# A change to a kernel

A Trainium2 kernel in Tile. Each change is traced through the code before it is run; then its result is given, and at the end why.

## The inputs

From the reference program:

~~~python
D_MODEL = 2048
BATCH = 1
SEQ = 256
DEPTH = 2
N_MIXERS = 2
N_MLA_LAYERS = (DEPTH + 1) // 2
N_SSM_LAYERS = DEPTH // 2
D_FF = 4 * D_MODEL
RMS_EPS = 1e-6
MLA_HEADS = 16
QK_NOPE_DIM = 128
QK_ROPE_DIM = 64
QK_HEAD_DIM = QK_NOPE_DIM + QK_ROPE_DIM
V_HEAD_DIM = 128
Q_LORA_RANK = 512
KV_LORA_RANK = 512
MLA_IN_DIM = Q_LORA_RANK + KV_LORA_RANK + QK_ROPE_DIM
ROPE_THETA = 10000.0
Q_BLOCK = 128
SSM_EXPAND = 2
SSM_D_INNER = SSM_EXPAND * D_MODEL
SSM_HEAD_DIM = 64
SSM_HEADS = SSM_D_INNER // SSM_HEAD_DIM
SSM_GROUPS = 8
SSM_HEADS_PER_GROUP = SSM_HEADS // SSM_GROUPS
SSM_STATE = 128
SSM_CONV_WIDTH = 4
SSM_CHUNK = 256
SSM_CONV_DIM = SSM_D_INNER + 2 * SSM_GROUPS * SSM_STATE
SSM_IN_DIM = SSM_D_INNER + SSM_CONV_DIM + SSM_HEADS
kernel_name = "hybrid_mla_mamba2_sqrelu_trunk"
~~~

The reference program's inputs, by name, type and shape:

~~~text
x: float32 [1, 256, 2048]
positions: int32 [1, 256]
mix_norm_g: float32 [2, 2048]
mlp_norm_g: float32 [2, 2048]
mlp_w_in: float32 [2, 2048, 8192]
mlp_w_out: float32 [2, 8192, 2048]
mla_w_in: float32 [1, 2048, 1088]
mla_q_norm_g: float32 [1, 512]
mla_w_uq: float32 [1, 512, 3072]
mla_kv_norm_g: float32 [1, 512]
mla_w_ukv: float32 [1, 512, 4096]
mla_qk_norm_q: float32 [1, 192]
mla_qk_norm_k: float32 [1, 192]
mla_w_o: float32 [1, 2048, 2048]
ssm_w_in: float32 [1, 2048, 10304]
ssm_conv_w: float32 [1, 4, 6144]
ssm_conv_b: float32 [1, 6144]
ssm_dt_bias: float32 [1, 64]
ssm_a_log: float32 [1, 64]
ssm_d: float32 [1, 64]
ssm_norm_g: float32 [1, 4096]
ssm_w_out: float32 [1, 4096, 2048]
~~~

## The kernel

This version passes the check below. Parts that the changes do not touch are left out, as marked.

~~~python
import math
from contextlib import ExitStack
import numpy as np
import concourse.bacc as bacc
import concourse.bass as bass
import concourse.tile as tile
from concourse import bass_utils, mybir
F32 = mybir.dt.float32
F32R = mybir.dt.float32r
I32 = mybir.dt.int32
AF = mybir.ActivationFunctionType
ALU = mybir.AluOpType
AX = mybir.AxisListType
PSUM = bass.MemoryType.PSUM
P = 128
S = 256
D = 2048
FF = 8192
EPS = 1e-6
HEADS = 16
UNITS = 8
HD = 192
GROUPS = 8
SCALE = HD ** -0.5
NEG = -1.0e30
LEAST = -3.0e38
MAGIC = 12582912.0
C_ID, C_G0, C_GQ, C_GK, C_MQ, C_TRI, C_SEL = 0, 128, 144, 336, 528, 656, 784
C_INV, C_DTB, C_ALOG, C_CW, C_CB, C_DSK, C_END = 848, 880, 944, 1008, 1200, 1248, 1312
def inv_two_pi_parts():
    from fractions import Fraction
    pi = Fraction(3141592653589793238462643383279502884197169399375105820974944592307816406286, 10 ** 75)
    rest, parts = 1 / (2 * pi), []
    for _ in range(5):
        e = math.floor(math.log2(float(rest)))
        step = Fraction(2) ** (e - 11)
        part = (rest / step).__floor__() * step
        parts.append(float(part))
        rest -= part
    return parts
class Unit:
    def __init__(self, key, nk, n, loads, make):
        self.key, self.nk, self.n, self.loads, self.make = key, nk, n, loads, make
class Load:
    def __init__(self, pool, src):
        self.pool, self.src, self.tile = pool, src, None
class Flow:
    def __init__(self, nc, pools, seq, ahead):
        self.nc, self.pools, self.ahead = nc, pools, ahead
        self.units = [u for entry in seq for u in entry(self)]
        self.loaded, self.done, self.at = 0, 0, 0
        self.split = {}
    def fetch(self, ld, cuts=None, beside=None):
        n = ld.src.shape[-1]
        ld.tile = self.pools[ld.pool].tile([P, 1024], F32, tag=ld.pool, name=f"w{ld.pool}{self.loaded}")
        for o, z in cuts or ((0, n),):
            if cuts:
                beside()
            self.nc.sync.dma_start(ld.tile[:, o:z], ld.src[:, o:z])
    def load(self, upto, cuts=None, beside=None):
        while self.loaded < min(upto, len(self.units)):
            for ld in self.units[self.loaded].loads:
                self.fetch(ld, cuts, beside)
            self.loaded += 1
    def halves(self, raw, n, step=None):
        nc = self.nc
        h = self.pools["wh"].tile([P, 1024], F32R, tag="wh", name=f"wh{self.done}")
        lo = self.pools["wl"].tile([P, 1024], F32R, tag="wl", name=f"wl{self.done}")
        for o in range(0, n, step or n):
            v = slice(o, o + (step or n))
            self.last = nc.scalar.activation(h[:, v], raw[:, v], AF.Copy)
            nc.vector.tensor_tensor(lo[:, v], raw[:, v], h[:, v].bitcast(F32), ALU.subtract)
        return h, lo
    def narrow_halves(self, raw):
        nc = self.nc
        out = []
        for q, p in enumerate(("wh", "wl")):
            t = self.pools[p].tile([P, 1024], F32R, tag=p, name=f"{p}{self.done}")
            v = t.rearrange("p (k r n) -> p k r n", r=2, n=64)
            w = raw.rearrange("p (k n) -> p k n", n=64)[:, 8 * q:8 * q + 8]
            nc.scalar.activation(v[:, :, 0], w, AF.Copy)
            nc.vector.tensor_tensor(v[:, :, 1], w, v[:, :, 0].bitcast(F32), ALU.subtract)
            out.append(t)
        return out
    def convert(self, upto):
        while self.done < min(upto, len(self.units)):
            self.load(self.done + 1)
            self.split[self.done] = self.units[self.done].make()
            self.done += 1
    def next(self, key):
        j, u = self.at, self.units[self.at]
        assert u.key == key, (u.key, key)
        self.load(j + 1 + self.ahead[0])
        self.convert(j + 1 + self.ahead[1])
        self.at += 1
        return u, self.split.pop(j)
    def more(self, key):
        return self.at < len(self.units) and self.units[self.at].key == key
    def piece(self, key):
        while True:
            u, (h, lo) = self.next(key)
            n = u.nk * u.n
            end = not self.more(key)
            yield (u.nk, h[:, :n].rearrange("p (k n) -> p k n", k=u.nk),
                   lo[:, :n].rearrange("p (k n) -> p k n", k=u.nk), end)
            if end:
                return
def classical(key, src, nk=4, n=512):
    def units(flow):
        out = []
        if n == 64:
            ld = Load("raw", src)
            return [Unit(key, nk, n, [ld], lambda: flow.narrow_halves(ld.tile))]
        for k in range(0, nk, 2):
            ld = Load("raw", src[:, k * n:(k + 2) * n])
            first = key == ("ain", "c", 0)
            out.append(Unit(key, 2, n, [ld], lambda ld=ld, f=first: flow.halves(ld.tile, 2 * n, 512 if f else None)))
        return out
    return units
def part(key, src):
    def units(flow):
        ld = Load("raw", src)
        return [Unit(key, 2, 512, [ld], lambda: flow.halves(ld.tile, 1024))]
    return units
def seven(layer, p, src):
    state = {}
    def quarter(d, i, j):
        return src[2 * i + d // 2, 2 * p + j][:, (d % 2) * 1024:(d % 2) * 1024 + 1024]
    def unit(flow, name, d):
# ... lines 130 to 133 left out
        def make():
# ... lines 135 to 145 left out
                out = halves("b11")
                nc.gpsimd.dma_start(st["b11"].tile, quarter(d, 1, 0), accum_op=ALU.add)
                return out
            return halves({"M1": "b11", "N4": "b11", "N5": "b12"}.get(name, name))
        def load(k, pool, q):
            st[k] = Load(pool, quarter(d, *q))
            return st[k]
        loads = {"M1": lambda: [load("b11", "rx", (0, 0))],
                 "N7": lambda: [load("b12", B12, (0, 1)), load("b22", "raw", (1, 1))],
                 "M2": lambda: [load("M2", "raw", (1, 0))], "N3": lambda: [load("N3", "raw", (1, 1))]}
        return Unit(("s", layer, p, name, d), 2, 512, loads.get(name, list)(), make)
    return unit
class Trunk:
    def __init__(self, tc, ctx, d, out):
        self.tc, self.nc, self.d, self.out = tc, tc.nc, d, out
        nc = self.nc
        pool = lambda name, bufs, **kw: ctx.enter_context(tc.tile_pool(name=name, bufs=bufs, **kw))
        self.c = pool("const", 1)
        self.st = pool("stat", 24)
        self.res = pool("res", 1)
        self.xtp = pool("xt", 8)
        self.k4 = pool("k4", 8)
        self.s2 = pool("s2", 8)
        self.gb = pool("gb", 2)
        self.wp = {"raw": pool("raw", 6), "wh": pool("wh", 4), "wl": pool("wl", 4)}
        self.queue, self.pump = [], None
        self.nsm = 0
        self.uid = 0
    def name(self, s):
        self.uid += 1
        return f"{s}_{self.uid}"
    def banks(self, ctx, *sizes):
        pools = [ctx.enter_context(self.tc.tile_pool(name=name, bufs=n, space=PSUM, reuse_waits="tile"))
                 for name, n in zip(("acc", "sm", "yp"), sizes)]
        self.acc, self.sm, self.yp = pools + pools[-1:] * (3 - len(pools))
    def ps(self, pool, name):
        return pool.tile([P, 512], F32, tag=pool.name, name=self.name(name))
    def later(self, n, fn):
        self.queue.append([n, fn])
    def tick(self):
        ready = []
        for e in self.queue:
            e[0] -= 1
        ready = [e for e in self.queue if e[0] < 0]
        self.queue = [e for e in self.queue if e[0] >= 0]
        for e in ready:
            e[1]()
        if self.pump:
            self.pump()
    def drain(self):
        while self.queue:
            self.tick()
    def stat(self, n):
        return self.st.tile([P, 16], F32, tag="st", name=self.name("st"))[:, :n]
    def scratch(self):
        return self.s2.tile([P, 512], F32, tag="s2", name=self.name("s2"))
    def acc_tile(self):
        return self.ps(self.acc, "acc")
    def bank(self, wide=True):
        if wide == "acc":
            return self.acc_tile()
        self.nsm += 1
        if wide and self.nsm % 2:
            return self.ps(self.yp, "yp")
        return self.ps(self.sm, "sm")
    def ktile(self, pool, dt=F32R):
        return pool.tile([P, 4, 256], dt, tag=pool.name, name=self.name(pool.name))
    def rsqrt(self, ssq, n, width, eps=EPS, scale=None):
        nc = self.nc
        r = self.stat(n)
        if width:
            ssq, v = self.stat(n), ssq
            nc.gpsimd.tensor_scalar(ssq, v, 1.0 / width, eps, ALU.mult, ALU.add)
        nc.gpsimd.tensor_tensor(r, ssq, self.mhalf[:, :n], ALU.pow)
        return r
    def square_sum(self, src, acc, scale=1.0):
        n = src.shape[-1]
        junk = self.scratch()
        self.nc.scalar.activation(junk[:, :n], src, AF.Square, scale=scale, accum_out=acc)
    def split_out(self, h, lo, src):
        self.nc.scalar.activation(h, src, AF.Copy)
        self.nc.vector.tensor_tensor(lo, src, h.bitcast(F32), ALU.subtract)
    def transposes(self, src, h, lo, t, wide=True):
        sl = slice(t * P, (t + 1) * P)
        self.transposed(src, h[:, :, sl], lo[:, :, sl], wide)
    def transposed(self, src, h, lo, wide=True):
        b = self.bank(wide)
        for j in range(4):
            self.nc.tensor.transpose(b[:, j * P:(j + 1) * P], src[:, j * P:(j + 1) * P], self.ident)
        self.split_out(h, lo, b.rearrange("p (k n) -> p k n", k=4))
    def block(self, keys, lhs, n=512, accs=None, first=True, last=True, mid=()):
        nc = self.nc
        if accs is None:
            accs = [self.acc_tile() for _ in range(2)]
        kt = 0
        for ik, key in enumerate(keys):
            for nk, wh, wl, end in self.flow.piece(key):
                en = last and ik == len(keys) - 1 and end
                for q in range(nk):
                    for t in range(2):
                        ah, al = lhs(kt + q, t)
                        nc.tensor.matmul(accs[t][:, :n], ah, wh[:, q, :], start=first and kt + q == 0, stop=False)
                        nc.tensor.matmul(accs[t][:, :n], al, wh[:, q, :], start=False, stop=False)
                for q in range(nk):
                    for t in range(2):
                        nc.tensor.matmul(accs[t][:, :n], lhs(kt + q, t)[0], wl[:, q, :], start=False, stop=en and q == nk - 1)
                kt += nk
                if not end:
                    for fn in mid:
                        fn()
            self.tick()
        return accs
    def products(self, accs, key, lhs, kt, first, last):
        nc = self.nc
        u, (h, lo) = self.flow.next(key)
        for q in range(2):
            k = 2 * kt + q
            wh, wl = h[:, q * 512:(q + 1) * 512], lo[:, q * 512:(q + 1) * 512]
            for t, b in enumerate(accs):
                ah, al = lhs(k, t)
                nc.tensor.matmul(b, ah, wh, start=first and q == 0, stop=False)
                nc.tensor.matmul(b, ah, wl, start=False, stop=False)
                nc.tensor.matmul(b, al, wh, start=False, stop=last and q == 1)
    def narrow_block(self, key, tiles, then, lag=1):
        nc = self.nc
        w = [t.rearrange("p (k n) -> p k n", n=P) for t in self.flow.next(key)[1]]
        acc = self.bank(False)
# ... lines 273 to 278 left out
        def fold():
            b = self.bank(False)
            for t in range(2):
                nc.tensor.matmul(b[:, t * 64:(t + 1) * 64], s[:, t * P:(t + 1) * P], self.cst[:, C_SEL:C_SEL + 64],
                                 start=True, stop=True)
            then(b)
        self.later(lag, fold)
        self.tick()
    def from_tiles(self, tiles, off=0):
        def lhs(kt, t):
            h, lo = tiles[(kt + off) // 4]
            sl = slice(t * P, (t + 1) * P)
            return h[:, (kt + off) % 4, sl], lo[:, (kt + off) % 4, sl]
        return lhs
    def boundary_begin(self, gain, by_tile=False):
        self.nx = {} if by_tile else [None] * 4
        self.by_tile = by_tile
        self.nx_ssq = self.stat(8)
        self.nx_gain = gain
    def gain_tile(self, src):
        t = self.gb.tile([P, 512], F32, tag="gb", name=self.name("gb"))
        self.nc.sync.dma_start(t, src)
        return t
    def finalize(self, nb, accs, wide=True):
        nc = self.nc
        g = self.gain_tile(self.nx_gain[nb])
# ... lines 305 to 321 left out
    def boundary_end(self):
        self.xT = self.nx
        self.set_rstd(self.nx_ssq)
    def set_rstd(self, ssq):
        tot = self.stat(2)
        self.nc.vector.tensor_reduce(tot, ssq.rearrange("p (t n) -> p t n", t=2), AX.X, ALU.add)
        r = self.rsqrt(tot, 2, D)
        keep = self.rs_pool[self.phase % 2]
        self.phase += 1
        self.nc.gpsimd.tensor_copy(keep[:, 0:2], r)
        self.nc.gpsimd.tensor_scalar(keep[:, 2:4], r, 0.5, None, ALU.mult)
        self.rs = [keep[:, t:t + 1] for t in range(2)]
        self.rsh = [keep[:, 2 + t:3 + t] for t in range(2)]
    def add_residual(self, nb, accs):
        for t in range(2):
            x = self.x[t][nb]
            self.nc.vector.tensor_tensor(x, accs[t], x, ALU.add)
    def start(self, seq):
        nc, d = self.nc, self.d
        self.flow = Flow(nc, self.wp, seq, (6, 3))
        cst = self.c.tile([P, C_END], F32, name="cst")
        self.cst = cst
        self.ident = cst[:, C_ID:C_ID + P]
        self.mhalf = self.c.tile([P, 16], F32, name="mhalf")
        warm = self.s2.tile([P, 512], F32R, tag="s2", name="warm")
        nc.vector.memset(warm.bitcast(F32), 1.0)
        bank = self.ps(self.sm, "warmed")
        for _ in range(WARM):
            nc.tensor.matmul(bank, warm[:, :P], warm, start=True, stop=True)
        nc.gpsimd.memset(self.mhalf, -0.5)
        nc.scalar.dma_start(cst[:, C_G0:C_GQ], d["cst"][:, C_G0:C_GQ])
        nc.scalar.activation(self.stat(1), self.mhalf[:, :1], AF.Copy)
        raws = [self.ktile(self.k4, F32) for _ in range(4)]
        parts = [(0, slice(k, k + 1)) for k in range(4)] + [(1, slice(0, 2)), (1, slice(2, 4)), (2, slice(0, 4)), (3, slice(0, 4))]
        def some_x():
            j, k = parts.pop(0)
            nc.sync.dma_start(raws[j][:, k], d["xT"][j][:, k])
        self.flow.load(2, ((0, 512), (512, 1024)), some_x)
        for u in range(3, 7):
            some_x()
            self.flow.load(u)
        self.pos = self.c.tile([P, 2], I32, name="pos")
        self.x = [[self.res.tile([P, 512], F32, name=f"x{t}{n}") for n in range(4)] for t in range(2)]
        self.rs_pool = [self.c.tile([P, 4], F32, name=f"rs{i}") for i in range(2)]
        self.phase = 0
        self.xT = [(self.ktile(self.xtp), self.ktile(self.xtp)) for _ in range(4)]
        def split_x(j, ks):
            h, lo = self.xT[j]
            for k in ks:
                g = cst[:, C_G0 + 4 * j + k:C_G0 + 4 * j + k + 1]
                if (j, k) == (0, 0):
                    nc.vector.tensor_scalar(h[:, k], raws[j][:, k], g, None, ALU.mult)
                else:
                    nc.scalar.activation(h[:, k], raws[j][:, k], AF.Copy, scale=g)
                nc.vector.scalar_tensor_tensor(lo[:, k], raws[j][:, k], g, h[:, k].bitcast(F32), ALU.mult, ALU.subtract)
        split_x(0, (0,))
        self.flow.convert(1)
        split_x(0, (1, 2))
        self.flow.convert(2)
        split_x(0, (3,))
        self.flow.load(7)
        nc.sync.dma_start(cst[:, :C_G0], d["cst"][:, :C_G0])
        nc.sync.dma_start(cst[:, C_GQ:], d["cst"][:, C_GQ:])
        nc.sync.dma_start(self.pos, d["pos"])
        split_x(1, range(4))
        ssq = self.stat(8)
        self.later(0, lambda: split_x(2, range(4)))
        self.later(1, lambda: split_x(3, range(4)))
        def stats(n):
            for t in range(2):
                nc.sync.dma_start(self.x[t][n], d["x"][t * P:(t + 1) * P, n * 512:(n + 1) * 512])
                self.square_sum(self.x[t][n], ssq[:, t * 4 + n:t * 4 + n + 1])
            if n == 3:
                self.set_rstd(ssq)
        for n, at in enumerate(X_AT):
            self.later(at, lambda n=n: stats(n))
    def mlp(self, layer, gain):
        with ExitStack() as ctx:
            self.banks(ctx, 4, 2, 2)
            mp = ctx.enter_context(self.tc.tile_pool(name="mlp", bufs=1, reuse_waits="tile"))
            for name, n in (("rx", 4), ("ry", 1)):
                self.flow.pools[name] = ctx.enter_context(self.tc.tile_pool(name=name, bufs=n, reuse_waits="tile"))
            self.flow.ahead = (4, 3)
            self.mlp_body(mp, layer, gain)
    def combinations(self, mp, xa):
        nc = self.nc
        f, S = {}, {}
        def whole(i, t):
            pool = "rx" if len(f) < 3 else "ry"
            f[i, t] = self.flow.pools[pool].tile([P, 1024], F32, tag=pool, name=self.name("xf"))
            h, lo = (v.rearrange("p k n -> p (k n)").bitcast(F32) for v in xa[i, t])
            nc.vector.tensor_tensor(f[i, t], h, lo, ALU.add)
            return f[i, t]
        def put(name, src, pool):
            S[name] = [(self.ktile(self.xtp).rearrange("p a b -> p (a b)") if pool is None else
                        pool.tile([P, 1024], F32R, name=self.name("s" + name))).rearrange("p (k n) -> p k n", n=P)
                       for _ in range(2)]
            self.split_out(*[v.rearrange("p k n -> p (k n)") for v in S[name]], src)
        def less(out, a, b):
            nc.vector.tensor_tensor(out, a, b, ALU.subtract)
            return out
        def one():
            a21, a11 = whole(0, 1), whole(0, 0)
            a22 = whole(1, 1)
            less(a22, a21, a22)
            put("N5", a22, mp)
            f["s1"] = a22
        def two():
            put("N7", less(f[0, 1], f[0, 1], f[0, 0]), mp)
            put("N6", less(f[0, 0], f[0, 0], f["s1"]), mp)
            a12 = whole(1, 0)
            less(a12, a12, f[0, 0])
        def three():
            put("N3", f[1, 0], None)
        return S, (one, two, three)
    def mlp_body(self, mp, layer, gain):
# ... lines 438 to 440 left out
        def hidden(r, pp, j, t):
            nc.scalar.activation(r, r, AF.Square)
            if (pp, j) not in us:
                us[pp, j] = (self.ktile(self.k4), self.ktile(self.k4))
            h, lo = us[pp, j]
            return lambda wide: self.transposes(r, h, lo, t, wide)
        def relu(src, t):
            r = self.scratch()
            nc.scalar.activation(r, src, AF.Relu, scale=rs[t])
            return r
        def lhs_x(kt, t):
            return [v[:, kt % 8] for v in xa[kt // 8, t]]
        def lhs_u(pp):
            return self.from_tiles([us[pp, 0], us[pp, 1]])
        S, steps = self.combinations(mp, xa)
        S["M1"], S["N4"], S["M2"] = xa[0, 0], xa[1, 1], xa[1, 0]
        out, bank, v, count = {}, {}, {}, {}
        due = []
        at = [0.0, 0.0]
        def when(us, fn):
            due.append((at[0] + us, fn))
        def move(us):
            at[0] += us
            for e in [e for e in due if e[0] <= at[0]]:
                due.remove(e)
                e[1]()
        def turn(r, p, j, t, us):
            fn = hidden(r, p, j, t)
            at[1] = max(at[0] + us, at[1] + TR_GAP)
            due.append((at[1], lambda: fn(False)))
        def pair_of_banks(pool):
            return [pool.tile([P, 512], F32, tag=pool.name, name=self.name(pool.name)) for _ in range(2)]
        sub = lambda o, a, b: nc.vector.tensor_tensor(o, a, b, ALU.subtract)
        plus = lambda o, a, b: nc.vector.tensor_tensor(o, a, b, ALU.add)
        def relu_in_place(r, t):
            nc.scalar.activation(r, r, AF.Relu, scale=rs[t])
            return r
# ... lines 478 to 505 left out
        for tok in tokens:
            key = (tok[0], layer) + tok[1:]
            if tok[0] == "s":
# ... lines 509 to 512 left out
                if count.setdefault(name, 0) % 4 == 0:
                    pool = self.sm if name == "N7" else self.acc
                    bank[name] = pool.tile([P, 512], F32, tag=pool.name, name=self.name("st"))
# ... lines 516 to 534 left out
            else:
                _, p, nb, o = tok
                if o == 0:
                    out[nb] = pair_of_banks(self.yp)
                self.products(out[nb], key, lhs_u(p), o, o == 0, o == 3)
                if o == 3:
# ... lines 541 to 546 left out
        for nb in range(4):
            keys = [("mo", layer, 7, nb, q) for q in range(2)]
            if gain is None and nb == 3:
                self.last_block(keys, lhs_u(7))
                break
            accs = self.block(keys, lhs_u(7))
            if gain is not None:
                self.finalize(nb, accs)
# ... lines 555 to 557 left out
        if gain is not None:
            self.boundary_end()
    def result(self, t, nb, cols, acc):
        x = self.x[t][nb][:, cols]
        self.nc.vector.tensor_tensor(x, acc[:, cols], x, ALU.add)
        self.nc.sync.dma_start(self.out[t * P:(t + 1) * P, nb * 512 + cols.start:nb * 512 + cols.stop], x)
    def last_block(self, keys, lhs):
        units = [(wh, wl) for key in keys for nk, wh, wl, end in self.flow.piece(key)]
        for t, cols in ((0, slice(0, 512)), (1, slice(0, 256)), (1, slice(256, 512))):
            acc = self.acc_tile()
            for i, (wh, wl) in enumerate(units):
                for q in range(2):
                    ah, al = lhs(2 * i + q, t)
                    for a, w in ((ah, wh), (al, wh), (ah, wl)):
                        self.nc.tensor.matmul(acc[:, cols], a, w[:, q, cols], start=i + q == 0 and w is wh and a is ah,
                                              stop=i == len(units) - 1 and q == 1 and w is wl)
            self.result(t, 3, cols, acc)
    def rope_tables(self, mp):
        nc = self.nc
        self.cc = mp.tile([P, 4, 64], F32, name="cc")
        self.ss = mp.tile([P, 4, 64], F32, name="ss")
        posf = self.stat(2)
        nc.vector.tensor_copy(posf, self.pos)
        ang = mp.tile([P, 2, 2, 32], F32, name="ang")
        inv = self.cst[:, C_INV:C_INV + 32]
        raw = mp.tile([P, 2, 32], F32, name="angr")
        for t in range(2):
            nc.vector.tensor_scalar(raw[:, t], inv, posf[:, t:t + 1], None, ALU.mult)
        hi = mp.tile([P, 2, 32], F32R, name="angh")
# ... lines 587 to 590 left out
        tot = mp.tile([P, 128], F32, name="angs")
        pr = mp.tile([P, 128], F32, name="angp")
        rd = mp.tile([P, 128], F32, name="angq")
        def fraction(v, c=MAGIC):
            nc.vector.tensor_scalar(rd, v, c, c, ALU.add, ALU.subtract)
            nc.vector.tensor_tensor(v, v, rd, ALU.subtract)
# ... lines 597 to 613 left out
    def rope_trig(self, mp, f, pr):
        nc = self.nc
        sn = pr[:, 0:64]
        cs = pr[:, 64:128]
        with self.tc.issue_after(self.flow.last.ins):
            nc.scalar.activation(sn, f, AF.Sin, scale=2 * math.pi)
            nc.scalar.activation(cs, f, AF.Sin, scale=math.pi)
        nc.vector.tensor_tensor(cs, cs, cs, ALU.mult)
        nc.vector.tensor_scalar(cs, cs, -2.0, 1.0, ALU.mult, ALU.add)
        sn3 = sn.rearrange("p (t f) -> p t f", t=2)
        cs3 = cs.rearrange("p (t f) -> p t f", t=2)
        for h in range(2):
            cv = self.cc.rearrange("p (t h) f -> p t h f", t=2)[:, :, h, :]
            sv = self.ss.rearrange("p (t h) f -> p t h f", t=2)[:, :, h, :]
            nc.gpsimd.tensor_copy(cv[:, :, 0:32], cs3)
            nc.gpsimd.tensor_copy(cv[:, :, 32:64], cs3)
            nc.gpsimd.tensor_copy(sv[:, :, 32:64], sn3)
            nc.gpsimd.tensor_scalar(sv[:, :, 0:32], sn3, -1.0, None, ALU.mult)
    def rope(self, mp, x, eng=None):
        nc = self.nc
        m = x.shape[2]
        cc, ss = (v.rearrange("p (t h) f -> p t h f", t=2)[:, :, 0:m] for v in (self.cc, self.ss))
        a = mp.tile([P, 4, 64], F32, tag="ropea", name=self.name("ra"), bufs=1).rearrange("p (t h) f -> p t h f", t=2)[:, :, 0:m]
        b = mp.tile([P, 4, 64], F32, tag="ropeb", name=self.name("rb"), bufs=1).rearrange("p (t h) f -> p t h f", t=2)[:, :, 0:m]
        nc.gpsimd.tensor_tensor(a, x, cc, ALU.mult)
        nc.gpsimd.tensor_tensor(b[:, :, :, 0:32], x[:, :, :, 32:64], ss[:, :, :, 0:32], ALU.mult)
        nc.gpsimd.tensor_tensor(b[:, :, :, 32:64], x[:, :, :, 0:32], ss[:, :, :, 32:64], ALU.mult)
        nc.gpsimd.tensor_tensor(x, a, b, ALU.add)
    def latent(self, accs, gain, tiles):
        nc = self.nc
        ssq = self.stat(2)
# ... lines 645 to 656 left out
    def mla(self, gain):
        nc, d = self.nc, self.d
        with ExitStack() as ctx:
            mp = ctx.enter_context(self.tc.tile_pool(name="mla", bufs=1, reuse_waits="tile"))
            self.mla_body(mp, gain)
    def mla_body(self, mp, gain):
        nc, d = self.nc, self.d
        cq = [mp.tile([P, 4, 256], F32R, name=f"cq{i}") for i in range(2)]
        ckv = [mp.tile([P, 4, 256], F32R, name=f"ckv{i}") for i in range(2)]
        mask = mp.tile([P, 384], F32, name="mask")
        def setup():
            nc.gpsimd.memset(mask[:, P:256], 0.0)
            for o in (0, 256):
                nc.scalar.activation(mask[:, o:o + P], self.cst[:, C_MQ:C_MQ + P], AF.Copy)
            self.rope_tables(mp)
        self.later(2, setup)
        xT = self.from_tiles(self.xT)
        accs = self.block([("ain", "c", q) for q in range(4)], xT)
        for fn in self.latent(accs, d["kvg"], ckv):
            self.later(3, fn)
        accs = self.block([("ain", "q", q) for q in range(4)], xT)
        lat = self.latent(accs, d["qg"], cq)
        kro = mp.tile([P, 2, 64], F32, name="kro")
        krss = mp.tile([P, 4], F32, name="krss")
        kraw = mp.tile([P, 2, 64], F32, name="kraw")
        def k_rope(b):
            for t in range(2):
                nc.vector.tensor_scalar(kraw[:, t], b[:, t * 64:(t + 1) * 64], self.rs[t], None, ALU.mult)
                for h in range(2):
                    self.square_sum(kraw[:, t], krss[:, 2 * t + h:2 * t + h + 1], scale=HD ** -0.5)
                nc.vector.tensor_tensor(kro[:, t], kraw[:, t], self.cst[:, C_GK + 128:C_GK + 192], ALU.mult)
            nc.vector.tensor_scalar(krss, krss, EPS, None, ALU.add)
        self.narrow_block(("ain", "r", 0), self.xT, k_rope)
        gq = self.cst[:, C_GQ:C_GQ + HD]
        gk = self.cst[:, C_GK:C_GK + HD]
        cqT, ckvT = self.from_tiles([cq]), self.from_tiles([ckv])
        oT = [(self.ktile(self.k4), self.ktile(self.k4)) for _ in range(4)]
        U = [dict() for _ in range(UNITS)]
        def s0q(u):
            U[u]["q"] = self.block([("uq", u)], cqT, n=384)
        def q_stats(u):
            accs = U[u]["q"]
            ssq = self.stat(4)
            for t in range(2):
                for h in range(2):
                    self.square_sum(accs[t][:, h * HD:(h + 1) * HD], ssq[:, 2 * t + h:2 * t + h + 1])
            U[u]["qr"] = self.rsqrt(ssq, 4, HD)
        def q_norm(u):
            accs, r = U[u]["q"], U[u]["qr"]
            qn = mp.tile([P, 2, 2 * HD], F32, tag="qn", name=f"qn{u}", bufs=2)
            for turned in (True, False):
                for t in range(2):
                    for h in range(2):
                        o, i, n = (256 + h * 64, P, 64) if turned else (h * P, 0, P)
                        nc.vector.scalar_tensor_tensor(qn[:, t, o:o + n], accs[t][:, h * HD + i:h * HD + i + n],
                                                       r[:, 2 * t + h:2 * t + h + 1], gq[:, i:i + n], ALU.mult, ALU.mult)
                if turned:
                    self.rope(mp, qn[:, :, 256:384].rearrange("p t (h f) -> p t h f", h=2))
            U[u]["qn"] = qn
        def s0kv(u, mid=()):
            accs = self.block([("ukv", u)], ckvT, mid=mid)
            v = mp.tile([P, 2, 2, P], F32, tag="v", name=f"v{u}", bufs=3)
            ssq, tot = self.stat(4), self.stat(4)
            for t in range(2):
                for h in range(2):
                    self.square_sum(accs[t][:, h * P:(h + 1) * P], ssq[:, 2 * t + h:2 * t + h + 1], scale=HD ** -0.5)
            nc.gpsimd.tensor_tensor(tot, ssq, krss, ALU.add)
            for t in range(2):
                nc.scalar.activation(v[:, t].rearrange("p h f -> p (h f)"), accs[t][:, 256:512], AF.Copy)
            U[u]["kv"], U[u]["kr"], U[u]["v"] = accs, self.rsqrt(tot, 4, 0), v
        def k_norm(u):
            accs, r = U[u]["kv"], U[u]["kr"]
            kn = mp.tile([P, 2, 2 * HD], F32, tag="kn", name=f"kn{u}", bufs=2)
            for t in range(2):
                for h in range(2):
                    rc = r[:, 2 * t + h:2 * t + h + 1]
                    nc.vector.scalar_tensor_tensor(kn[:, t, h * P:(h + 1) * P], accs[t][:, h * P:(h + 1) * P], rc, gk[:, 0:P],
                                                   ALU.mult, ALU.mult)
                    nc.scalar.activation(kn[:, t, 256 + h * 64:320 + h * 64], kro[:, t], AF.Copy, scale=rc)
            U[u]["kn"] = kn
        def s1(u, name):
            src = U[u][name + "n"]
            dst = self.ktile(self.xtp, F32)
            for i in range(2):
                b = self.bank()
                parts = 2 - i
                for j in range(parts):
                    for t in range(2):
                        o = j * 256 + t * P
                        k = (2 * i + j) * P
                        nc.tensor.transpose(b[:, o:o + P], src[:, t, k:k + P], self.ident)
                v = b[:, :parts * 256].rearrange("p (k n) -> p k n", k=parts)
                if (i == 0) == (name == "q"):
                    nc.vector.tensor_copy(dst[:, 2 * i:2 * i + parts], v)
                else:
                    nc.scalar.activation(dst[:, 2 * i:2 * i + parts], v, AF.Copy)
            U[u][name + "T"] = dst
        def s2(u):
            qT, kT = U[u]["qT"], U[u]["kT"]
            p = self.ktile(self.xtp, F32).rearrange("p a b -> p (a b)")
            mx, nm, sm, rc = self.stat(4), self.stat(4), self.stat(4), self.stat(4)
            spans = ((0, P), (P, 384))
            parts = ((0, P), (P, 256))
            bs = [self.bank() for h in range(2)]
            for h in range(2):
                for o, n in parts:
                    nc.tensor.matmul(bs[h][:, o:o + n], qT[:, h, o:o + P], kT[:, h, :n], start=o == 0, stop=False,
                                     skip_group_check=o > 0)
            for o, n in parts:
                for h in range(2):
                    r = slice(64 * h, 64 * h + 64)
                    nc.tensor.matmul(bs[h][:, o:o + n], qT[r, 2, o:o + P], kT[r, 2, :n], start=False, stop=True,
                                     skip_group_check=o > 0)
            for h in range(2):
# ... lines 771 to 776 left out
                for i, (a, z) in enumerate(spans):
                    j = 2 * h + i
                    v = p[:, h * 384 + a:h * 384 + z]
                    nc.scalar.activation(v, v, AF.Exp, bias=nm[:, j:j + 1], scale=SCALE, accum_out=sm[:, j:j + 1])
                nc.vector.reciprocal(rc[:, 2 * h:2 * h + 2], sm[:, 2 * h:2 * h + 2])
                for i, (a, z) in enumerate(spans):
                    j = 2 * h + i
# ... lines 784 to 786 left out
        def s3(u):
            p = U[u]["p"]
            pT = self.ktile(self.xtp, F32).rearrange("p a b -> p (a b)")
            for h in range(2):
                b = self.bank()
                for i in range(3):
                    nc.tensor.transpose(b[:, i * P:(i + 1) * P], p[:, h * 384 + i * P:h * 384 + (i + 1) * P], self.ident)
                if h == 0:
                    nc.vector.tensor_copy(pT[:, 0:384], b[:, 0:384])
                else:
                    nc.scalar.activation(pT[:, 384:768], b[:, 0:384], AF.Copy)
            U[u]["pT"] = pT
        def s4(u):
            pT, v = U[u]["pT"], U[u]["v"]
            b = self.bank()
            for h in range(2):
                o = h * 256
                nc.tensor.matmul(b[:, o:o + 256], v[:, 0, h], pT[:, h * 384:h * 384 + 256], start=True, stop=False)
                nc.tensor.matmul(b[:, o + P:o + 256], v[:, 1, h], pT[:, h * 384 + 256:h * 384 + 384], start=False, stop=True)
            h, lo = oT[u // 2]
            k = (u % 2) * 2
            self.split_out(h[:, k:k + 2], lo[:, k:k + 2], b.rearrange("p (k n) -> p k n", k=2))
            U[u].clear()
        lhs = self.from_tiles(oT)
        wo = lambda nb, qs: [("wo", q, nb) for q in qs]
        def wob(nb, q, accs=None):
            return self.block(wo(nb, [q]), self.from_tiles(oT, 4 * q), accs=accs, first=q == 0, last=q == 3)
        s0kv(0, lat)
        self.rope(mp, kro.unsqueeze(2))
        s0q(0)
        q_stats(0)
        k_norm(0)
        s0q(1)
        q_norm(0)
        q_stats(1)
        s0kv(1)
        q_norm(1)
        k_norm(1)
        a0 = a1 = None
        for u in range(UNITS):
            s1(u, "q")
            s1(u, "k")
            if u + 2 < UNITS:
                s0q(u + 2)
                q_stats(u + 2)
            elif u == UNITS - 2:
                a0 = wob(0, 0)
            else:
                wob(0, 2, a0)
            if u:
                s4(u - 1)
            s2(u)
            if u + 2 < UNITS:
                with self.tc.issue_after(U[u]["nm"].ins):
                    q_norm(u + 2)
                s0kv(u + 2)
            elif u == UNITS - 2:
                wob(0, 1, a0)
            else:
                self.boundary_begin(gain, True)
                a1 = wob(1, 0)
            s3(u)
            if u + 2 < UNITS:
                k_norm(u + 2)
        wob(1, 1, a1)
        s4(UNITS - 1)
        wob(1, 2, a1)
        wob(0, 3, a0)
        self.finalize(0, a0)
        wob(1, 3, a1)
        self.finalize(1, a1)
        for nb in (2, 3):
            self.finalize(nb, self.block(wo(nb, range(4)), lhs))
        self.boundary_end()
    def ssm(self, gain):
        with ExitStack() as ctx:
            self.banks(ctx, 4, 4)
            sp = ctx.enter_context(self.tc.tile_pool(name="ssm", bufs=1, reuse_waits="tile"))
            dp = ctx.enter_context(self.tc.tile_pool(name="cum", bufs=1, space=bass.MemoryType.DRAM))
            self.ssm_body(sp, dp, gain)
    def ssm_body(self, sp, dp, gain):
        nc, d, cst = self.nc, self.d, self.cst
        lhs_x = self.from_tiles(self.xT)
        xT, rs = self.xT, self.rs
        dt = sp.tile([P, 2, 64], F32, name="dt")
        cumT = sp.tile([P, 2, 64], F32, name="cumT")
        edge = sp.tile([P, 2, 64], F32, name="edge")
        cumD = dp.tile([32, 2 * S], F32, name="cumD")
        cb, fm, xg, xd, yT, ws = {}, {}, {}, {}, {}, {}
        ready, gated = set(), set()
        cm, decayed, brought, asked, last, turn_of = {}, {}, {}, set(), [-99.0], [0]
        at, due = [0.0, 0.0], []
        count = [0]
        def when(us, fn):
            count[0] += 1
            due.append((at[0] + us, count[0], fn))
        def small(us, fn, gap=2.6):
            at[1] = max(at[0] + us, at[1] + gap)
            when(at[1] - at[0], fn)
        def move(us):
            at[0] += us
            while due and min(due)[0] <= at[0]:
                e = min(due)
                due.remove(e)
                e[2]()
# ... lines 892 to 894 left out
        def evac(accs):
            ev = []
            for t in range(2):
                e = self.scratch()
                nc.scalar.activation(e, accs[t], AF.Copy, scale=rs[t])
                ev.append(e)
            return ev
        def conv(ev, ct, dst, after, lag=8):
            def half(j):
                b = self.ps(self.sm, "sm")
                for k in range(2):
                    for t in range(2):
# ... lines 907 to 923 left out
        def bc_done(name, i, accs):
            t = self.ktile(self.k4, F32)
            fm[name, i] = t
            def after():
                if ("B", i) in fm and ("C", i) in fm and name == "C":
                    for g in range(4 * i, 4 * i + 4):
                        small(7, lambda g=g: cb_group(g))
            conv(evac(accs), (32 if name == "B" else 40) + 4 * i,
                 lambda j, a: t[:, 2 * j:2 * j + 2].rearrange("p a b -> p (a b)"), after, 8)
        def cb_group(g):
            B, C = fm["B", g // 4][:, g % 4], fm["C", g // 4][:, g % 4]
            b = self.ps(self.sm, "sm")
            nc.tensor.matmul(b[:, 0:256], B[:, 0:P], C, start=True, stop=True)
            nc.tensor.matmul(b[:, 256:384], B[:, P:256], C[:, P:256], start=True, stop=True)
            at[0] += 0.65
            t = sp.tile([P, 3, P], F32, name=f"cb{g}")
            for i in range(2):
                nc.vector.tensor_tensor(t[:, i], b[:, 2 * i * P:2 * i * P + P], diagonal(), ALU.mult)
            nc.scalar.activation(t[:, 2], b[:, P:256], AF.Copy)
            cb[g] = t
            decay(g)
        def dt_products():
            w = [t.rearrange("p (k n) -> p k n", n=P) for t in self.flow.next(("si", "dt", 0, 0))[1]]
            acc = self.ps(self.sm, "sm")
            for kt in range(16):
                for i in range(2):
                    nc.tensor.matmul(acc[:, :256], w[kt // 8][:, kt % 8], xT[kt // 4][i][:, kt % 4],
                                     start=kt == 0 and i == 0, stop=kt == 15 and i == 1)
            v = self.scratch()
            nc.vector.tensor_copy(v[:, :256], acc[:, :256])
            def fold():
                b = self.ps(self.sm, "sm")
                for t in range(2):
                    nc.tensor.matmul(b[:, t * 64:(t + 1) * 64], v[:, t * P:(t + 1) * P], cst[:, C_SEL:C_SEL + 64],
                                     start=True, stop=True)
                dt_chain(b)
# ... lines 960 to 988 left out
            def cums():
                b = self.ps(self.sm, "sm")
                nc.tensor.matmul(b[:64, 0:P], la[:, 0], diagonal(), start=True, stop=True)
                nc.tensor.matmul(b[:64, P:256], la[:, 0], ones[:, 0:P], start=True, stop=False)
                nc.tensor.matmul(b[:64, P:256], la[:, 1], diagonal(), start=False, stop=True)
                at[0] += 0.7
                nc.scalar.activation(cum, b[:64, 0:256], AF.Copy)
                nc.scalar.dma_start(cumD.rearrange("a (b s) -> (a b) s", b=2), cum)
                small(2, back)
            def back():
                b = self.ps(self.sm, "sm")
# ... lines 1000 to 1012 left out
        def x_done(g, accs):
# ... lines 1014 to 1016 left out
            def dst(j, a):
                fmx[j] = a
                return a
            def back(t):
                b = self.ps(self.sm, "sm")
# ... lines 1022 to 1025 left out
                x = sp.tile([P, 512], F32, tag="xtm", name=f"xtm{g}_{t}", bufs=XTM)
                nc.scalar.activation(x, b, AF.Copy)
                w = sp.tile([P, 512], F32, tag="xd", name=f"xd{g}_{t}", bufs=XD)
# ... lines 1029 to 1038 left out
            def across(xw):
                b = self.ps(self.sm, "sm")
                nc.tensor.matmul(b, cb[g][:, 2], xw, start=True, stop=True)
                at[0] += 0.9
                far = self.scratch()
                nc.vector.tensor_tensor(heads_of(far), heads_of(b), spread(edge[:, 1], g), ALU.mult)
                nc.gpsimd.tensor_tensor(xg[g][1], xg[g][1], far, ALU.add)
            def after():
                small(10, lambda: back(0))
                small(10, lambda: back(1))
            conv(ev, 4 * g, dst, after)
        def decay_begin(g):
            if g >= GROUPS:
                return
            cm[g] = sp.tile([P, 8, 2, P], F32, tag="cm", name=f"cm{g}", bufs=2)
# ... lines 1054 to 1056 left out
            def exponent(i):
                for k in (2 * i, 2 * i + 1):
                    for t in range(2):
                        v = cm[g][:, k, t]
                        nc.scalar.activation(v, v, AF.Relu, bias=cumT[:, t, 8 * g + k:8 * g + k + 1], scale=-1.0)
# ... lines 1062 to 1064 left out
        def decay(g):
            if g not in asked or g not in cb or g in decayed:
                return
            nc.scalar.activation(cm[g], cm[g], AF.Exp, scale=-1.0)
            scores = cb[g][:, 0:2].rearrange("p t n -> p (t n)").unsqueeze(1).to_broadcast([P, 2, 2 * P])
            for i in range(4):
                v = cm[g][:, 2 * i:2 * i + 2].rearrange("p a t n -> p a (t n)")
                nc.vector.tensor_tensor(v, v, scores, ALU.mult)
            decayed[g] = at[0]
            next_product()
        def next_product():
            g = turn_of[0]
            if g in decayed and g in brought:
                turn_of[0] += 1
                last[0] = max(decayed[g] + 10, brought[g] + 9, last[0] + 16)
                small(last[0] - at[0], lambda: product(g))
                next_product()
# ... lines 1082 to 1092 left out
            def done():
                ready.add(g)
                gate(g)
                decay_begin(g + 2)
            when(2, done)
        def z_done(g, accs):
            ws[g] = []
            for t in range(2):
                w = self.scratch()
                nc.scalar.activation(w, accs[t], AF.Silu, scale=rs[t])
                ws[g].append(w)
            gate(g)
# ... lines 1105 to 1117 left out
            def turn(t):
                sl = slice(t * P, (t + 1) * P)
                b = self.ps(self.sm, "sm")
                for j in range(4):
                    nc.tensor.transpose(b[:, j * P:(j + 1) * P], ws[g][t][:, j * P:(j + 1) * P], self.ident)
                at[0] += 0.45
                self.split_out(yT[g][0][:, :, sl], yT[g][1][:, :, sl], b.rearrange("p (k n) -> p k n", k=4))
# ... lines 1125 to 1128 left out
        accs = None
# ... lines 1130 to 1166 left out
def yT_of(yT, i):
    return [yT[2 * i], yT[2 * i + 1]]
XTM, XD = 6, 4
# ... lines 1170 to 1182 left out
X_AT = (1, 2, 3, 3)
SSM_ORDER = ["B0", "dt0", "C0", "x0", "x1", "B1", "C1", "z0", "z1", "x2", "x3", "o0", "z2", "z3", "x4", "x5", "o1",
             "z4", "z5", "x6", "x7", "o201", "z6", "z7", "o223"]
B12 = "raw"
WARM = 7
LATE5 = ()
TR = (10, 8, 7, 7, 5)
TR_GAP = 4
PAUSE = 2.7
def merged(p, blocks):
# ... lines 1193 to 1196 left out
    vector = {"M1": 1.22, "N4": 1.22, "M2": 1.22, "N3": 1.22}
    pe = 28 * 1.36 + 2.72 * len(units) + 16 * 0.11
    ve = (40 - len(LATE5)) * 1.22 + 1.22 * len(units) + 1.37 * len(blocks) + 11 * 0.68
    t = work = 0.0
    rest, done, out = -9.0, {}, []
    def ready(n, d):
        if n in ("N4", "N5"):
            return t >= done.get(("N6", d), 1e9) + 12 or (n, d) in main
        if n == "M2":
            return t >= done.get(("M1", 3), 1e9) + 7
        if n == "N3":
            return t >= max(done.get((q, 3), 1e9) for q in ("N5", "N6")) + 7
        return True
    while main or late or second or units:
        op = next((q for q in (late, main, second) if q and ready(*q[0])), None)
        filler = t >= rest and len(units) > (4 if p == 7 and op else 0)
        if filler and (op is None or work > t * ve / pe - 2):
            b, o = units.pop(0)
# ... lines 1215 to 1230 left out
def plan():
    out = [("c", 0, 0, o) for o in range(8)]
    for p in range(1, 8):
        first = [(("o", p - 2, 3), 4)] if p > 1 else [(("c", 0, 1), 8)]
        out += merged(p, first + [(("o", p - 1, nb), 4) for nb in range(4 if p == 7 else 3)])
    return out
def sequence(d):
    seq = []
    add = lambda *a: seq.append(classical(*a))
    for j, name in ((1, "c"), (0, "q")):
        for q in range(4):
            add(("ain", name, q), d["ain"][q, j])
    add(("ain", "r", 0), d["ainr"], 16, 64)
    uq = lambda u: add(("uq", u), d["uq"][u], 4, 384)
    ukv = lambda u: add(("ukv", u), d["ukv"][u])
    wo = lambda nb, qs: [add(("wo", q, nb), d["wo"][q, nb]) for q in qs]
    ukv(0)
    uq(0), uq(1)
    ukv(1)
    for u in range(2, UNITS):
        uq(u)
        ukv(u)
    wo(0, (0, 1, 2)), wo(1, (0, 1, 2))
    wo(0, (3,)), wo(1, (3,))
    wo(2, range(4)), wo(3, range(4))
    def mlp(i):
        mi, mo = d[f"mi{i}"], d[f"mo{i}"]
        unit = [seven(i, p, mi) for p in range(8)]
        for tok in plan():
            if tok[0] == "s":
                seq.append(lambda flow, t=tok: [unit[t[1]](flow, *t[2:])])
            else:
                kind, p, j, o = tok
                src = mi[o // 2, 2 * p + j] if kind == "c" else mo[2 * p + o // 2, j]
                seq.append(part((kind, i) + tok[1:], src[:, (o % 2) * 1024:(o % 2) * 1024 + 1024]))
        for nb in range(4):
            for q in range(2):
                add(("mo", i, 7, nb, q), mo[14 + q, nb])
    mlp(0)
    col = lambda name, i: {"z": 0, "x": 8, "B": 16, "C": 18}[name] + i
    so = lambda k, nb: add(("so", k, nb), d["so"][k, nb])
    for tok in ssm_plan():
        if tok[0] == "dt":
            add(("si", "dt", 0, 0), d["sidt"], 16, 64)
        else:
            kind, name, i, o = tok
            src = d["so"][2 * name + o // 2, i] if kind == "o" else d["si"][o // 2, col(name, i)]
            seq.append(part((("so",) if kind == "o" else ("si",)) + (name, i, o), src[:, (o % 2) * 1024:(o % 2) * 1024 + 1024]))
    for pair in ((0, 1), (2, 3)):
        for k in (6, 7):
            for nb in pair:
                so(k, nb)
    mlp(1)
    return seq
def trunk(tc, d, out):
    with ExitStack() as ctx:
        ctx.enter_context(tc.manual_schedule(engines={mybir.EngineType.PE}))
        k = Trunk(tc, ctx, d, out)
        with ExitStack() as front:
            k.banks(front, 8)
            k.start(sequence(d))
            k.mla(d["g"][0])
        k.mlp(0, d["g"][1])
        k.ssm(d["g"][2])
        k.mlp(1, None)
        k.drain()
def pieces(w, n=512):
    K, N = w.shape
    return np.ascontiguousarray(w.reshape(K // 512, 4, P, N // n, n).transpose(0, 3, 2, 1, 4)).reshape(K // 512, N // n, P, 4 * n)
def narrow(w):
    return np.ascontiguousarray(w.reshape(16, P, 64).transpose(1, 0, 2)).reshape(P, 1024)
def rows(v, n):
    return np.ascontiguousarray(np.broadcast_to(v.reshape(-1, 1, n), (v.size // n, P, n)))
def kernel(x, positions, mix_norm_g, mlp_norm_g, mlp_w_in, mlp_w_out,
# ... lines 1305 to 1316 left out
    a["ainr"] = narrow(mi[:, 1024:])
    a["uq"] = pieces(f(mla_w_uq)[0], 384)[0]
    kv = f(mla_w_ukv)[0].reshape(512, UNITS, 2, 2, P).transpose(0, 1, 3, 2, 4).reshape(512, 4096)
    a["ukv"] = pieces(kv)[0]
    a["wo"] = pieces(f(mla_w_o)[0])
    for i in range(2):
        a[f"mi{i}"] = pieces(f(mlp_w_in)[i])
# ... lines 1324 to 1338 left out
        np.eye(P, dtype=np.float32), f(mix_norm_g)[0].reshape(16, P).T, rep(f(mla_qk_norm_q)[0]), rep(f(mla_qk_norm_k)[0]),
        upper * np.float32(NEG), np.triu(one), sel, rep(inv), rep(f(ssm_dt_bias)[0]),
        rep(f(ssm_a_log)[0]), cw, f(ssm_conv_b)[0].reshape(48, P).T, rep(f(ssm_d)[0])], axis=1, dtype=np.float32))
    assert a["cst"].shape[1] == C_END
    nc = bacc.Bacc("TRN2", target_bir_lowering=False, num_devices=1, dynamic_dma_scratch_size=4096)
    d = {k: nc.dram_tensor(k, v.shape, I32 if k == "pos" else F32, kind="ExternalInput").ap() for k, v in a.items()}
    out = nc.dram_tensor("out", (S, D), F32, kind="ExternalOutput").ap()
# ... lines 1346 to 1350 left out
~~~

## The check

Each version is built for the chip and then run in the instruction-level simulator with its race detector on. The run must end, and the outputs must be finite and agree with the reference within bounds. A version can fail by a data race, a semaphore race, a deadlock, NaN or inf, wrong values, a read of memory that it has not written, or a refusal by the build. The simulator fills memory that was never written with NaN and refuses most reads of bytes that still belong to an earlier tile. Tile gives a tile its slot at its first write; tiles of one tag take their slots in the order in which the code first writes them, while other ready work may be reordered; a deadlock over slots is found when the kernel is built.

## Change 1, to the kernel above

~~~diff
--- before.py
+++ after.py
@@ -155,6 +155,13 @@
                  "M2": lambda: [load("M2", "raw", (1, 0))], "N3": lambda: [load("N3", "raw", (1, 1))]}
         return Unit(("s", layer, p, name, d), 2, 512, loads.get(name, list)(), make)
     return unit
+class Ring:
+    name = "bank"
+    def __init__(self, pools):
+        self.pools, self.n = pools, 0
+    def tile(self, *a, **kw):
+        self.n += 1
+        return self.pools[(self.n - 1) % len(self.pools)].tile(*a, **kw)
 class Trunk:
     def __init__(self, tc, ctx, d, out):
         self.tc, self.nc, self.d, self.out = tc, tc.nc, d, out
@@ -629,7 +636,7 @@
             nc.gpsimd.tensor_copy(cv[:, :, 32:64], cs3)
             nc.gpsimd.tensor_copy(sv[:, :, 32:64], sn3)
             nc.gpsimd.tensor_scalar(sv[:, :, 0:32], sn3, -1.0, None, ALU.mult)
-    def rope(self, mp, x, eng=None):
+    def rope(self, mp, x):
         nc = self.nc
         m = x.shape[2]
         cc, ss = (v.rearrange("p (t h) f -> p t h f", t=2)[:, :, 0:m] for v in (self.cc, self.ss))
@@ -692,8 +699,10 @@
         cqT, ckvT = self.from_tiles([cq]), self.from_tiles([ckv])
         oT = [(self.ktile(self.k4), self.ktile(self.k4)) for _ in range(4)]
         U = [dict() for _ in range(UNITS)]
+        def fixed(i):
+            return [pool.tile([P, 512], F32, tag="bank", name=self.name("acc")) for pool in self.bk[i:i + 2]]
         def s0q(u):
-            U[u]["q"] = self.block([("uq", u)], cqT, n=384)
+            U[u]["q"] = self.block([("uq", u)], cqT, n=384, accs=fixed(4 if u == 1 else 2))
         def q_stats(u):
             accs = U[u]["q"]
             ssq = self.stat(4)
@@ -714,7 +723,7 @@
                     self.rope(mp, qn[:, :, 256:384].rearrange("p t (h f) -> p t h f", h=2))
             U[u]["qn"] = qn
         def s0kv(u, mid=()):
-            accs = self.block([("ukv", u)], ckvT, mid=mid)
+            accs = self.block([("ukv", u)], ckvT, accs=fixed(6 if u == 1 else 0), mid=mid)
             v = mp.tile([P, 2, 2, P], F32, tag="v", name=f"v{u}", bufs=3)
             ssq, tot = self.stat(4), self.stat(4)
             for t in range(2):
@@ -809,8 +818,9 @@
             U[u].clear()
         lhs = self.from_tiles(oT)
         wo = lambda nb, qs: [("wo", q, nb) for q in qs]
-        def wob(nb, q, accs=None):
-            return self.block(wo(nb, [q]), self.from_tiles(oT, 4 * q), accs=accs, first=q == 0, last=q == 3)
+        def wob(nb, q, accs, first=False):
+            return self.block(wo(nb, [q]), self.from_tiles(oT, 4 * q), accs=accs, first=first, last=q == 3)
+        self.acc = self.sm = self.yp = Ring(self.bk[4:])
         s0kv(0, lat)
         self.rope(mp, kro.unsqueeze(2))
         s0q(0)
@@ -819,18 +829,23 @@
         s0q(1)
         q_norm(0)
         q_stats(1)
+        self.acc = self.sm = self.yp = Ring(self.bk[:2])
+        s1(0, "k")
         s0kv(1)
         q_norm(1)
         k_norm(1)
         a0 = a1 = None
         for u in range(UNITS):
             s1(u, "q")
-            s1(u, "k")
+            if u:
+                s1(u, "k")
+            else:
+                self.acc = self.sm = self.yp = Ring(self.bk[4:])
             if u + 2 < UNITS:
                 s0q(u + 2)
                 q_stats(u + 2)
             elif u == UNITS - 2:
-                a0 = wob(0, 0)
+                a0 = wob(0, 0, fixed(2), True)
             else:
                 wob(0, 2, a0)
             if u:
@@ -844,7 +859,7 @@
                 wob(0, 1, a0)
             else:
                 self.boundary_begin(gain, True)
-                a1 = wob(1, 0)
+                a1 = wob(1, 0, fixed(0), True)
             s3(u)
             if u + 2 < UNITS:
                 k_norm(u + 2)
@@ -1287,7 +1302,8 @@
         ctx.enter_context(tc.manual_schedule(engines={mybir.EngineType.PE}))
         k = Trunk(tc, ctx, d, out)
         with ExitStack() as front:
-            k.banks(front, 8)
+            k.bk = [front.enter_context(tc.tile_pool(name=f"bank{i}", bufs=1, space=PSUM, reuse_waits="tile")) for i in range(8)]
+            k.acc = k.sm = k.yp = Ring(k.bk)
             k.start(sequence(d))
             k.mla(d["g"][0])
         k.mlp(0, d["g"][1])
~~~

### Trace

1. The hunks in order.
 - `Ring`: a rotating front over one-slot pools, with `name = "bank"`.
 - `rope`: drops the unused `eng`.
 - `fixed(i)`: takes one tile from each of `bk[i]` and `bk[i+1]`, tag "bank", [128,512] F32.
 - `s0q`: banks 2,3 (4,5 for u=1).
 - `s0kv`: banks 0,1 (6,7 for u=1).
 - `wob`: takes `accs` and `first` explicitly.
 - Rings: `bk[4:]` before `s0kv(0)`, `bk[:2]` before `s1(0,"k")`, `bk[4:]` again inside u=0.
 - `s1(0,"k")`: moves ahead of `s0kv(1)`.
 - `a0` on banks 2,3; `a1` on banks 0,1.
 - `trunk`: one 8-slot PSUM pool becomes eight 1-slot pools.

2. Space and legality. A tile is 512 × 4 = 2048 bytes, one bank, and eight pools make eight banks, as before. `ps` passes `tag=pool.name`, which for a Ring is "bank", the tag that `fixed` uses, so each pool has one tag and one slot. `bank()` picks `yp` or `sm`, and both are the same Ring. `mlp` calls `self.banks(ctx, 4, 2, 2)` after `front` has closed, so 16 KiB is not exceeded. This closes.

3. With one slot per pool, a new tile's first write waits for every accessor of the former tile. PE keeps the written order (`manual_schedule`). Could a PE write wait for a reader that depends on later PE work? The banks are walked from the start.
 - The full Ring gives `warmed` bank 0, the "c" block banks 1,2 and the "q" block banks 3,4.
 - The "c" latent functions carry a count of 3, so they run on the fourth tick of the "q" block. That tick comes after the block's last matmul, so no open accumulator is in the way even if the Ring turns.
 - Then `narrow_block` takes a bank, and its `fold` runs on the tick of `s0kv(0)`.
 - The inside of `latent` is left out. Its accumulators come from finished blocks, so their readers need no later accumulation into them.

4. `s0kv(0, lat)`: `fixed(0)` gives banks 0,1, held before by `warmed` and a finished "c" accumulator. The `ukv` entry has two units of nk=2, so `mid` runs once, between the pieces, with banks 0,1 open. The Ring was set to `bk[4:]` just before, so the `lat` functions and `fold` cannot ask for bank 0 or 1. The line `self.acc = self.sm = self.yp = Ring(self.bk[4:])` closes this one.

5. Preamble, continued.
 - `s0q(0)` takes 2,3, finished "c" and "q" accumulators. `k_norm(0)` then reads 0,1.
 - `s0q(1)` takes 4,5, whose holders are early transposes or finished accumulators. `q_norm(0)` reads 2,3.
 - The Ring becomes banks 0,1, and `s1(0,"k")` writes bank 0 then bank 1. Their `kv` readers in `s0kv(0)` and `k_norm(0)` are already written, and `kn` exists from `k_norm(0)`.
 - `s0kv(1)` takes 6,7; `q_norm(1)` frees 4,5; `k_norm(1)` frees 6,7.
 No weight key moved: ukv0, uq0, uq1, ukv1 still matches `sequence`, since `s1` takes no unit.

6. u=0.
 - `s1(0,"q")` uses the two-bank Ring at count 2, so banks 0,1 again, after the "k" copies read them. Then the Ring is 4..7.
 - `s0q(2)` takes 2,3, already read by `q_norm(0)`. `s2(0)` takes 4,5, read by `q_norm(1)`.
 - `q_norm(2)` is ordered behind `U[0]["nm"]`, which needs only `s2(0)`; that needs nothing from `q_norm(2)`.
 - `s0kv(2)` takes 0,1 after the "q" copies; `s3(0)` takes 6,7 after `k_norm(1)`.
 No cycle appears.

7. Middle trip u=1. `s1` takes 4,5 and 6,7; `s0q(3)` takes 2,3, which `q_norm(2)` has read; `s4(0)` takes 4; `s2(1)` takes 5,6; `s0kv(3)` takes 0,1, freed by `k_norm(2)`; `s3(1)` takes 7,4. Two score banks are open at most, and they are adjacent in a ring of four. Each reuse follows a written reader.

8. SBUF slots for the moved `s1(0,"k")`: `xtp` has 8 slots, all held by `xT`. Its last visible MLA reader is `narrow_block`, which is earlier. `kT` and `qT` swap allocation order for u=0, and both are stored in `U[0]` before `s2(0)`. `kn` and `qn` with two slots keep their release order.

9. End of the loop.
 - u=6: `a0` takes 2,3 after `q_norm(7)`, which u=5 wrote. `first=True` sets `start` at kt+q=0 only. Calls (0,1), (0,2) and (0,3) use `first=False`, and q=3 sets `last`.
 - u=7: `a1` takes 0,1 after `k_norm(7)`, then goes on likewise.
 The Trainium skill's PSUM page says a `first_mm` clears its whole bank over the quadrants written. Each accumulator owns a bank, so Ring work on 4..7 cannot clear `a0` or `a1`. The flags come out as before.

10. Tail: `self.block(wo(nb, range(4)), lhs)` for nb 2 and 3 has `accs=None`, so its accumulators come from the four-bank Ring. Could a deferred transpose from `finalize` come round to an open accumulator? With accumulators at Ring counts n and n+1, transposes during ticks 1 to 3 take n+2 and n+3; a third would take the bank of `accs[0]` and wait on matmuls behind it on PE, a deadlock. The fourth tick is harmless. `finalize` is partly left out, so its number of bank requests and its lag are not shown.
 - If each call makes two transposes due at the next tick, those of `finalize(0)` run on the tick of `wob(1,3)`, and those of `finalize(1)` run on tick 1 of block 2 on exactly n+2 and n+3. Block 3 repeats that.
 - A lag of one tick would put four requests in block 2 and stop the build.
 No printed line settles this, so it stays a possible fault only.

11. Races: Tile's tracking orders reuse across engines. Every tile is a full bank, so two live tiles never share one. The printed call sites of `rope` pass no `eng`.

12. Weighing. Every printed reuse has its readers written before the next write, with no cycle, no unwritten read and unchanged arithmetic. The riskiest visible access is the `lat` transposes inside the open `s0kv(0)` group, closed by the Ring on `bk[4:]`. The one remaining danger is the four-bank Ring under deferred `finalize` work, which would be a deadlock at build. The forecast is a pass, with deadlock the main alternative.

Verdict before the run: it passes the check (chance of passing: 64 in 100).

### Result

The version passed the check.

## Why change 1 passed

A near version deadlocked:

~~~text
DeadlockException: Deadlock detected!
Tile wh22_805 (needed by I-807, InstActivation from kernel.py::71) is waiting for a slot of tag 'wh' of pool 'wh' (bufs=4); all of that tag's slots are held by wh18_612, wh19_664, wh20_715, wh21_747.
Tile sm_64_731 (needed by I-732, InstMatmult from kernel.py::241) is waiting for a slot of tag 'bank' of pool 'bank0' (bufs=1); all of that tag's slots are held by acc_62_711.
Tile wraw28_881 (needed by I-882, InstDMACopy from kernel.py::59) is waiting for a slot of tag 'raw' of pool 'raw' (bufs=6); all of that tag's slots are held by wraw22_662, wraw23_713, wraw24_745, wraw25_803, wraw26_821, wraw27_863.
[cut]
~~~

From that version to this one:

~~~diff
--- before.py
+++ after.py
@@ -821,4 +821,5 @@
         def wob(nb, q, accs, first=False):
             return self.block(wo(nb, [q]), self.from_tiles(oT, 4 * q), accs=accs, first=first, last=q == 3)
+        self.acc = self.sm = self.yp = Ring(self.bk[4:])
         s0kv(0, lat)
         self.rope(mp, kro.unsqueeze(2))
~~~

The easiest place to break is `s0kv(0, lat)`. Its `fixed(0)` opens accumulators in `bank0` and `bank1`. Between the two `ukv` pieces, `for fn in mid: fn()` makes PE transposes while both accumulators still await matmuls.

The line `self.acc = self.sm = self.yp = Ring(self.bk[4:])` before that call confines those requests to banks 4 to 7.

The near version lacks only that line, so the eight-bank Ring keeps turning. Its message has `sm_64_731` waiting for `bank0`, held by `acc_62_711`, which is likely the first tile of `fixed(0)`.

A count fits: `warmed` takes bank 0, the "c" block 1 and 2, the "q" block 3 and 4. If `latent`, partly left out, makes two requests, they take 5 and 6, `narrow_block` takes 7, and the next request returns to bank 0.

The waiting `InstMatmult` is then ahead of the remaining matmuls into `acc_62_711` in PE's manual order, so the slot is never released. The waits on `wh` and `raw` likely follow from the stalled PE.

The deciding rule comes from code and message: a one-slot pool gives its slot to a new tile only after all accesses to the old one, and PE keeps the written order.

On a chip. No chip run of this version is shown, and a pass in the simulator leaves that open.

The trace in hindsight. The forecast was right. Step 4 decided it: it placed `mid` inside the open `fixed(0)` group and named the line that the near version lacks. Recounted: `xT` fills 8 `xtp` slots, `mid` runs once, and u=1 uses banks 4,5 and 6,7, then 4, then 5,6, then 7,4.

Step 10 rested on left-out `finalize` lines and guessed its requests and lag. The pass settles that doubt: the four-bank Ring deadlocks nowhere in the tail, though the lag itself is still unseen. Step 3 also lacked the inside of `latent`.

To carry over. When a change pins accumulators to one-slot PSUM pools and lets other PE work rotate over the same pools, list each callback that runs between an accumulator's first and last matmul. Check that the rotation in force there leaves out the pinned banks.
